# A change to a kernel

A Trainium2 kernel in Tile for eight cores. Each change is traced through the code before it is run; then its result is given, and at the end why.

## The inputs

From the reference program:

~~~python
D_MODEL = 1024
BATCH = 1
SEQ = 128
DEPTH = 2
DEC_BATCH = 1
DEC_SEQ = 1024
PAST_LEN = 256
GRID_W = 64
N_MIXERS = 2
N_GLA_LAYERS = (DEPTH + N_MIXERS - 1) // N_MIXERS
N_FNET_LAYERS = DEPTH // N_MIXERS
GLA_HEADS = 4
GLA_QK = D_MODEL // 2
GLA_V = D_MODEL
GLA_DK = GLA_QK // GLA_HEADS
GLA_DV = GLA_V // GLA_HEADS
GATE_RANK = 16
GATE_TAU = 16.0
CHUNK = 64
GLA_IN = 2 * GLA_QK + 2 * GLA_V + 2 * GATE_RANK
FNET_GROUPS = 4
FNET_GW = D_MODEL // FNET_GROUPS
FFN_DIM = 2816
CONV_W = 3
EPS = 1e-6
kernel_name = "hybrid_gla_fnet_diffusion_step"
_drawn_inputs = setup_float32
def setup_float32(seed: int = 0) -> dict:
    key = jax.random.key(0)
    ks = jax.random.split(key, 24)
    f32 = jnp.float32
    nrm = lambda k, shape, s: jax.random.normal(k, shape, f32) * s
    D = D_MODEL
    return {
        'x_prompt': nrm(ks[0], (BATCH, SEQ, D), 1.0),
        'x_sample': nrm(ks[1], (DEC_BATCH, DEC_SEQ, D), 1.0),
        'state_gla': nrm(ks[2], (DEC_BATCH, N_GLA_LAYERS, 2, GLA_HEADS, GLA_DK, GLA_DV), 0.5),
        'c': nrm(ks[3], (DEC_BATCH, D), 1.0),
        'c_ctx': nrm(ks[4], (D,), 1.0),
        'norm_mix_g': 1.0 + nrm(ks[5], (DEPTH, D), 0.02),
        'norm_ffn_g': 1.0 + nrm(ks[6], (DEPTH, D), 0.02),
        'w_mod': nrm(ks[7], (DEPTH, D, 6 * D), 0.5 * D ** -0.5),
        'b_mod': nrm(ks[8], (DEPTH, 6 * D), 0.02),
        'gla_w_in': nrm(ks[9], (N_GLA_LAYERS, D, GLA_IN), D ** -0.5),
        'gla_w_g2': nrm(ks[10], (N_GLA_LAYERS, 2, GATE_RANK, GLA_QK), GATE_RANK ** -0.5),
        'gla_b_g': nrm(ks[11], (N_GLA_LAYERS, 2, GLA_QK), 0.1),
        'gla_norm_g': 1.0 + nrm(ks[12], (N_GLA_LAYERS, GLA_DV), 0.02),
        'gla_w_o': nrm(ks[13], (N_GLA_LAYERS, GLA_V, D), GLA_V ** -0.5),
        'fnet_w_in': nrm(ks[14], (N_FNET_LAYERS, D, D), D ** -0.5),
        'fnet_w_o': nrm(ks[15], (N_FNET_LAYERS, D, D), D ** -0.5),
        'ffn_w_up': nrm(ks[16], (DEPTH, D, 2 * FFN_DIM), D ** -0.5),
        'ffn_conv_w': nrm(ks[17], (DEPTH, CONV_W, FFN_DIM), CONV_W ** -0.5),
        'ffn_conv_b': nrm(ks[18], (DEPTH, FFN_DIM), 0.02),
        'ffn_w_down': nrm(ks[19], (DEPTH, FFN_DIM, D), FFN_DIM ** -0.5),
        'final_norm_g': 1.0 + nrm(ks[20], (D,), 0.02),
    }
def setup_float32(seed=0):
    import zlib
    import numpy as np
    out = dict(_drawn_inputs(seed))
    spreads = {}
    factors = {'state_gla': 8.0,
     'norm_ffn_g': 7.225,
     'gla_norm_g': 8.0,
     'ffn_conv_b': 8.0,
     'final_norm_g': 2.946}
    for name, (base, spread) in spreads.items():
        noise = np.random.default_rng([zlib.crc32(name.encode()), seed]).standard_normal(out[name].shape)
        drawn = base * np.exp(spread * noise) if base else spread * noise
        out[name] = __import__('jax').numpy.asarray(drawn.astype(out[name].dtype))
    for name, factor in factors.items():
        out[name] = (out[name] * factor).astype(out[name].dtype)
    return out
def setup_inputs():
    return {k: jnp.asarray(v).astype(jnp.bfloat16) for k, v in setup_float32(0).items()}
~~~

## The kernel

This version passes the check below. Parts that the changes do not touch are left out, as marked.

~~~python
import numpy as np
import ml_dtypes
from concourse import bass, mybir
BF = mybir.dt.bfloat16
F32 = mybir.dt.float32
OP = mybir.AluOpType
AF = mybir.ActivationFunctionType
AX = mybir.AxisListType
ALL = [list(range(8))]
C8 = ("core_a", "core_b", "hbm")
T = 144
FB = [(0, 128), (128, 128), (256, 96)]
def input_shard_spec():
    return {
        "x_prompt": (None, C8, None),
        "x_sample": (None, C8, None),
        "state_gla": (None, None, None, ("core_a", "core_b"), None, "hbm"),
        "c": (None, C8),
        "c_ctx": (C8,),
        "w_mod": (None, C8, None),
        "ffn_conv_w": (None, None, C8),
        "ffn_conv_b": (None, C8),
        "ffn_w_down": (None, C8, None),
    }
def _tables():
# ... lines 26 to 31 left out
    sb = ((p[:, None] >= np.arange(16)[None, :]) & (p[:, None] < 16)).astype(np.float64)
# ... lines 33 to 45 left out
    for par in range(2):
        a2 = 2 * np.pi * ((t[:, None] * (2 * m + par)[None, :]) % 1024) / 1024
        for cs, fn in enumerate((np.cos, np.sin)):
            v = (fn(a2) / 32).reshape(4, 128, 8, 2, 32).transpose(1, 0, 3, 2, 4).reshape(128, 4, 2, 256)
            big[:, :, :, par, cs, :] = v
    return small.astype(ml_dtypes.bfloat16), big.reshape(128, 8192).astype(ml_dtypes.bfloat16)
def kernel(tc, ins, outs):
    nc = tc.nc
    V, S, P, G = nc.vector, nc.scalar, nc.tensor, nc.gpsimd
    ET = mybir.EngineType
    small_np, big_np = _tables()
    small_d = nc.inline_tensor(small_np)
    big_d = nc.inline_tensor(big_np)
    pid = nc.partition_id()
    SYNC = mybir.DependencyInfo(mybir.DependencyClass.Sync, mybir.DependencyReason.DATA)
    with tc.sbuf_pool(name="sb", bufs=1) as sp, tc.psum_pool(name="ps", bufs=8) as pp, \
            tc.manual_schedule(engines={ET.PE, ET.Activation, ET.DVE, ET.SP}):
        def sb(shape, dt=BF, name=None, tag=None, bufs=1):
            return sp.tile(shape, dt, name=name, tag=tag or name, bufs=bufs)
        def ps(dt=F32):
            return pp.tile([128, 512 if dt == F32 else 1024], dt, name="ps", tag="ps")
        def ld(out, in_, eng=None, after=None):
            i = (eng or nc.sync).dma_start(out=out, in_=in_)
            if after is not None:
                tc.add_manual_dep(i.ins, after.ins.name, SYNC)
            return i
        chain = []
        st = {}
        def ldc(out, in_, n=3):
            i = ld(out, in_, after=chain[-n] if len(chain) >= n else None)
            chain.append(i)
            return i
        def coll(dst, src, pat, kind):
            with tc.collective(replica_groups=ALL, shared_outs=[dst], sems=1) as cc:
                (recv,) = cc.sems
                inc = cc.remote_dma_broadcast_einops(dst, src, remote_sem=recv, **{kind: pat})
                cc.wait_inc(recv, inc, acquire=[dst])
        def coll_n(dsts, srcs, kw):
            with tc.collective(replica_groups=ALL, shared_outs=list(dsts), sems=len(dsts)) as cc:
                inc = [cc.remote_dma_broadcast_einops(d, s_, remote_sem=m, **kw) for d, s_, m in zip(dsts, srcs, cc.sems)]
                for d, n, m in zip(dsts, inc, cc.sems):
                    cc.wait_inc(m, n, acquire=[d])
        A2A = {"rearrange": "R p S f -> S p R f"}
        AGP = {"repeat": "R p f -> S p R f"}
        def a2a(dst, src):
            coll(dst, src, "R p S f -> S p R f", "rearrange")
        def ag(dst, src):
            coll(dst, src, "R p f -> S p R f", "repeat")
        def warm(n):
            if n <= 0:
                return
            p = ps()
            for _ in range(n):
                P.matmul(p[:, 0:512], cst[:, 128:256], cst[:, 0:512], start=True, stop=True)
        def TT(o, a, b, op):
            return V.tensor_tensor(o, a, b, op)
        NLE = "natural_log_exp_and_others"
        SIL = "silu_and_others"
        cst = sb([128, small_np.shape[1]], BF, "cst")
        xl = sb([128, 1024], BF, "xl", tag="act", bufs=3)
        xc = sb([16, 1024], BF, "xc", tag="og")
        craw = sb([128, 2], BF, "craw")
        vrows = sb([128, 128], BF, "vrows")
        vrows2 = sb([10, 128], BF, "vrows2")
        cwr = sb([8, 352], BF, "cwr", tag="tmp")
        wm0 = sb([128, 6144], BF, "wm0")
        wqk = sb([128, 8, 1056], BF, "wqk")
        wv = sb([128, 8, 1024], BF, "wv")
        wr = sb([128, 8, 1024], BF, "wr")
        wo = sb([128, 8, 1024], BF, "wo")
        w2 = sb([33, 1024], BF, "w2", tag="A")
        s0 = sb([128, 2, 128], BF, "s0")
        epst = sb([128, 1], F32, "epst")
        V.memset(epst[:], 1e-6)
        V.memset(w2[:], 0.0)
        G1 = sb([128, 5632], BF, "G1", tag="wu")
        vct = sb([128, 1024], BF, "vct")
        ksct = G1[:, 3200:4224].rearrange("p (a t) -> p a t", a=8)
# ... lines 124 to 129 left out
        ld(craw[:, 0:1], ins["c"][0].rearrange("(p a) -> p a", a=1), nc.scalar)
        S.preload_act_table_set(SIL)
        ld(craw[:, 1:2], ins["c_ctx"][:].rearrange("(p a) -> p a", a=1))
        ld(wm0[:, 0:2048], ins["w_mod"][0, :, 0:2048])
# ... lines 134 to 153 left out
        S.activation(sc[:], craw[:], AF.Silu)
        S.preload_act_table_set(NLE)
        MOD = sb([128, 96, 2], F32, "MOD")
        BM = sb([128, 128], F32, "BM")
# ... lines 158 to 160 left out
        def mods_part(b0, b1, w, cs):
            p = ps()
            for b in range(b0, b1):
                P.matmul(p[:, (b - b0) * 2:(b - b0) * 2 + 2], w[:, (b % 48) * 128 - cs:(b % 48) * 128 + 128 - cs], sc[:], start=True, stop=True)
            return V.tensor_copy(mp[:, b0:b1, :].rearrange("p a b -> p (a b)"), p[:, 0:(b1 - b0) * 2])
        def mods_ag(b0, b1):
            n = (b1 - b0) * 2
            ag(mall[:, :, 0:n], mp[:, b0:b1, :].rearrange("p a b -> p (a b)"))
        def mods_sum(b0, b1):
            n = (b1 - b0) * 2
            mv = MOD[:, b0:b1, :].rearrange("p a b -> p (a b)")
            V.tensor_reduce(mv, mall[:, :, 0:n].rearrange("p r f -> p f r"), AX.X, OP.add)
            TT(MOD[:, b0:b1, :], MOD[:, b0:b1, :], BM[:, b0:b1].unsqueeze(2).to_broadcast([128, b1 - b0, 2]), OP.add)
# ... lines 174 to 213 left out
        def rstd_of(sqv, w, out, n=1024.0):
            p = ps()
            for k in range(8):
                P.matmul(p[:, 0:w], ones, sqv[:, k, :], start=(k == 0), stop=(k == 7))
            S.activation(out, p[:, 0:w], AF.Ln, bias=epst[:], scale=1.0 / n)
            S.activation(out, out, AF.Exp, scale=-0.5)
        def gain(l, j, goff):
            g = sb([128, 8, 2], F32, f"G{l}{j}")
            b0 = l * 48 + (j + 1) * 8
            V.scalar_tensor_tensor(g[:], MOD[:, b0:b0 + 8, :], 1.0, BM[:, goff:goff + 8].unsqueeze(2).to_broadcast([128, 8, 2]), OP.add, OP.mult)
            b1 = l * 48 + j * 8
            return g, MOD[:, b1:b1 + 8, :]
        g, bb = gain(0, 0, 96)
        hT = sb([128, 8, T], BF, "h")
# ... lines 228 to 232 left out
        TT(hT[:, :, 128:144], hct[:], bb[:, :, 1:2].to_broadcast([128, 8, 16]), OP.add)
        def proj(w, c0, rhs, nb, evict, group=2, wd=T):
            for b in range(0, nb, group):
                p = ps()
                for i in range(group):
                    for k in range(8):
                        P.matmul(p[:, i * wd:(i + 1) * wd], w[:, k, c0 + (b + i) * 128:c0 + (b + i + 1) * 128], rhs(k), start=(k == 0), stop=(k == 7))
                evict(b, p)
        p = ps()
# ... lines 242 to 251 left out
        gm = sb([128, 8 * T], F32, "gm", tag="xg")
        gl_ = sb([128, 8 * T], F32, "gl_", tag="yrA")
        PP = sb([128, 2, 4 * T + 1], F32, "PP", tag="u")
        V.memset(PP[:, 0, 0:1], 0.0)
        V.memset(PP[:, 1, 0:1], 0.0)
        for z in range(2):
            for i0 in (0, 2):
                p = ps()
                for i in range(2):
                    s = z * 4 + i0 + i
                    P.matmul(p[:, i * T:(i + 1) * T], w2[:, s * 128:(s + 1) * 128], glr[:], start=True, stop=True)
                c0, c1 = (z * 4 + i0) * T, (z * 4 + i0 + 2) * T
                S.activation(gl_[:, c0:c1], p[:, 0:2 * T], AF.Abs)
# ... lines 265 to 271 left out
        KS = G1[:, 1152:2176].rearrange("p (a t) -> p a t", a=8)
        kst = G1[:, 2176:3200].rearrange("p (a t) -> p a t", a=8)
        El = G1[:, 4224:5248].rearrange("p (a t) -> p a t", a=8)
        KSC = G1[:, 5248:5376].rearrange("p (a t) -> p a t", a=8)
        hk = lambda k: hT[:, k, :]
        f2 = lambda ap: ap.rearrange("p a t -> p (a t)")
        proj(wqk, 512, hk, 4, lambda b, p: S.copy(f2(qk[:, 4 + b:6 + b, :]), p[:, 0:2 * T]))
        DD1 = sb([128, 2, 8, 128], F32, "DD1", tag="HA")
        DD2 = sb([128, 2, 8, 128], F32, "DD2", tag="HB")
# ... lines 281 to 284 left out
        EAB = sb([128, 4, 8, 128], BF, "EAB", tag="yrB")
# ... lines 286 to 289 left out
        QS = sb([128, 8, 128], BF, "QS", tag="act", bufs=3)
        W3 = sb([128, 3072], BF, "W3", tag="wd")
        QD, KD, XL = (W3[:, i * 1024:(i + 1) * 1024].rearrange("p (a t) -> p a t", a=8) for i in range(3))
        QC = sb([128, 8, 16], BF, "QC")
        KDC = sb([128, 8, 16], BF, "KDC")
        r16 = 1.0 / 16
        PSz = [PP[:, z, 0:576].rearrange("p (s t) -> p s t", t=T) for z in range(2)]
        PIz = [PP[:, z, 1:577].rearrange("p (s t) -> p s t", t=T) for z in range(2)]
        bc = lambda ap, n: ap.to_broadcast([128, 4, n])
        zsl = [slice(0, 4), slice(4, 8)]
        ql, kl = qk[:, 0:4, 0:128], qk[:, 4:8, 0:128]
        qc, kc = qk[:, 0:4, 128:144], qk[:, 4:8, 128:144]
        M_ = lambda o, a, b: TT(o, a, b, OP.mult)
        vt = sb([128, 1024], BF, "vt", tag="act", bufs=3)
        def vproj(b):
            p = ps()
            for i in range(2):
                for k in range(8):
                    P.matmul(p[:, i * T:(i + 1) * T], wv[:, k, (b + i) * 128:(b + i + 1) * 128], hT[:, k, :], start=(k == 0), stop=(k == 7))
            S.copy(f2(vT[:, b:2 + b, :]), p[:, 0:2 * T])
        def GD(z):
            zs, X, PS_, PI_ = zsl[z], (PIz if z == 0 else PSz)[z], PSz[z], PIz[z]
            GT = lambda o, a, b: G.tensor_tensor(o, a, b, OP.subtract)
            for i in range(2):
                GT(Dd[:, zs, 64 * i:64 * i + 64], X[:, :, 64 * i:64 * i + 64], bc(PI_[:, :, 64 * i + 31:64 * i + 32], 64))
            GT(Dl[:, zs, :], X[:, :, 0:128], bc(PI_[:, :, 63:64], 128))
            if z == 1:
                GT(D2[:, zs, :], X[:, :, 0:128], bc(PI_[:, :, 127:128], 128))
                GT(Dc2[:, zs, :], X[:, :, 128:144], bc(PI_[:, :, 143:144], 16))
            else:
                GT(D1[:, zs, :], X[:, :, 0:128], bc(PS_[:, :, 0:1], 128))
                GT(Dc1[:, zs, :], X[:, :, 128:144], bc(PS_[:, :, 128:129], 16))
        for z in range(2):
            zs, X, PS_, PI_ = zsl[z], (PIz if z == 0 else PSz)[z], PSz[z], PIz[z]
            zc = slice(z * 4 * T, (z + 1) * 4 * T)
            V.tensor_tensor_scan(PP[:, z, 1:577], gm[:, zc], gl_[:, zc], 0.0, OP.add, OP.subtract)
            if z == 0:
# ... lines 327 to 333 left out
                vproj(4)
            else:
                TT(D1[:, zs, :], X[:, :, 0:128], bc(PS_[:, :, 0:1], 128), OP.subtract)
                TT(Dc1[:, zs, :], X[:, :, 128:144], bc(PS_[:, :, 128:129], 16), OP.subtract)
# ... lines 338 to 352 left out
        for b in range(8):
            P.transpose(pv[:, b * 128:(b + 1) * 128], vT[:, b, 0:128], ident)
        S.copy(vt[:, 0:512], pv[:, 0:512])
        S.copy(vt[:, 512:1024], pv[:, 512:1024])
        S.activation(dec[:], dec[:], AF.Exp, scale=r16)
        pkc = ps(BF)
# ... lines 359 to 361 left out
        for b in range(8):
            P.transpose(pvc[0:16, b * 128:(b + 1) * 128], vT[:, b, 128:144], ident)
        Us2 = sb([128, 2, 8, 130], F32, "Us2", tag="ysA")
        Ur2 = sb([128, 2, 8, 130], F32, "Ur2", tag="ysB")
        UsL32, UsC32, UrL32, UrC32 = Us2[:, 0], Us2[:, 1], Ur2[:, 0], Ur2[:, 1]
# ... lines 367 to 370 left out
        for h in range(4):
            p = ps()
            for z in range(2):
                P.matmul(p[:, z * 256:(z + 1) * 256], kst[:, 4 * z + h, :], vt[:, h * 256:(h + 1) * 256], start=True, stop=True)
            o = UsL[:, 2 * h:2 * h + 2, 0:256].rearrange("p a (z d) -> p z a d", z=2)
            i = p[:].rearrange("p (z a d) -> p z a d", z=2, a=2)
            ev = (S.copy if h % 2 == 0 else V.tensor_copy)(o, i)
        a2a(UrL32, UsL32)
        ld(wm0[:, 2048:5120], ins["w_mod"][0, :, 2048:5120], after=ev)
        ld(wo[:, :, 0:256], wov[:, :, 0:256])
# ... lines 381 to 383 left out
        V.tensor_scalar(Dc2[:, 4:8, :], Dc2[:, 4:8, :], 1280.0, None, OP.min)
        S.copy(f2(ksct[0:16]), pkc[0:16, :])
        S.copy(vct[0:16, :], pvc[0:16, :])
        S.copy(xT[:, :, 0:128], px[:].rearrange("p (k t) -> p k t", k=8))
# ... lines 388 to 390 left out
        RS = sb([128, 8, T], BF, "RS")
        proj(wr, 0, hk, 8, lambda b, p: rsb.append(p))
        S.activation(Ep, Dd, AF.Exp, scale=r16)
        S.activation(Em, Dd, AF.Exp, scale=-r16)
# ... lines 395 to 406 left out
        def chain_step(ch, c, eng=V):
            src, dst, u = (c, c + 1, c) if ch % 2 == 0 else (8 - c, 7 - c, 7 - c)
            eng.scalar_tensor_tensor(Sh[ch][:, dst, :], Sh[ch][:, src, :], dcv[ch // 2][:, u, ch % 2:ch % 2 + 1], (UrL, UrC)[ch // 2][:, u, (ch % 2) * 128:(ch % 2) * 128 + 128], OP.mult, OP.add)
# ... lines 410 to 412 left out
        for n in (3, 2, 2):
# ... lines 414 to 419 left out
            c0 += n
        a2a(Sall[:, 0], SsL)
        S.activation(E1[:, 0:4, :], D1[:, 0:4, :], AF.Exp, scale=r16)
        S.activation(E2[:, 4:8, :], D2[:, 4:8, :], AF.Exp, scale=-r16)
# ... lines 424 to 434 left out
        def ctx_chain(c0, c1):
            for c in range(c0, c1):
                for ch in range(2, 4):
                    chain_step(ch, c)
            st["cc"] = V.tensor_copy(SsC[:, c0:c1, 0:128], Sh[2][:, c0:c1, :])
            V.tensor_copy(SsC[:, 8 - c1:8 - c0, 128:256], Sh[3][:, 9 - c1:9 - c0, :])
        A = sb([128, 8, 128], BF, "A")
# ... lines 442 to 444 left out
        for z in range(2):
            p = ps()
            for h in range(4):
                s = 4 * z + h
                P.matmul(p[:, h * 128:(h + 1) * 128], KD[:, s, :], QD[:, s, :], start=True, stop=True)
            for h in range(4):
                s = 4 * z + h
                P.matmul(p1[:, s * 64:(s + 1) * 64], XL[:, s, :], XL[:, s, 64:128] if z == 0 else XL[:, s, 0:64], start=True, stop=True)
            evA = TT(A[:, 4 * z:4 * z + 4, :], p[:].rearrange("p (h t) -> p h t", h=4), mask[z].unsqueeze(1).to_broadcast([128, 4, 128]), OP.mult)
        ld(wo[:, :, 512:768], wov[:, :, 512:768], after=evA)
        ld(wo[:, :, 768:1024], wov[:, :, 768:1024])
        p1v = p1[:].rearrange("p (s t) -> p s t", s=8)
        S.copy(A[0:64, 0:4, 64:128], p1v[0:64, 0:4])
        V.tensor_copy(A[64:128, 4:8, 0:64], p1v[64:128, 4:8])
        warm(5)
        S.preload_act_table_set(SIL)
        for i in range(4):
            S.activation(f2(RS[:, 2 * i:2 * i + 2, :]), rsb[i][:, 0:2 * T], AF.Silu)
        M_(QS[:, z0, :], ql, E1[:, z0, :])
        evq = M_(QS[:, z1, :], ql, E2[:, z1, :])
        def ctx_prep():
            M_(QC[:, z0, :], qc, Ec1[:, z0, :])
            M_(QC[:, z1, :], qc, Ec2[:, z1, :])
            M_(KDC[:, z0, :], kc, Ecd[:, z0, :])
            M_(KDC[:, z1, :], kc, Ecd[:, z1, :])
        def ctx_qk():
            p = ps()
            for s in range(8):
                P.matmul(p[0:16, s * 16:(s + 1) * 16], KDC[:, s, :], QC[:, s, :], start=True, stop=True)
            for z in range(2):
                TT(Ac[0:16, 4 * z:4 * z + 4, :], p[0:16, 64 * z:64 * z + 64].rearrange("p (h t) -> p h t", h=4), mask16[z][0:16].unsqueeze(1).to_broadcast([16, 4, 16]), OP.mult)
# ... lines 476 to 487 left out
        HALF = ((0, 64), (64, 80), (64, 64), (128, 16), (64, 40), (104, 40))
        PARTS = (((0, 64, 0),), ((0, 64, 0), (64, 80, 1)), ((0, 64, 0),), ((0, 16, 1),), ((0, 40, 0),), ((0, 24, 0), (24, 40, 1)))
        orstd = sb([128, 4, T], F32, "orstd")
        def o_mm(gr):
            c0, w = HALF[gr]
            p = ps()
            vv, AA, qq, ss, cc = (vct, Ac, QC, SaC, 0) if gr == 3 else (vt, A, QS, SaL, c0)
            for blk in range(8):
                h = blk // 2
                o = p[:, blk * w:(blk + 1) * w]
                for z in range(2):
                    P.matmul(o, vv[:, blk * 128:(blk + 1) * 128], AA[:, 4 * z + h, cc:cc + w], start=(z == 0), stop=False)
                for z in range(2):
                    P.matmul(o, ss[:, blk, z * 128:(z + 1) * 128], qq[:, 4 * z + h, cc:cc + w], start=False, stop=(z == 1))
            pv = p[:, 0:8 * w].rearrange("p (b t) -> p b t", b=8)
            return pv
        def o_sq(gr, pv):
            c0, w = HALF[gr]
            S.activation(osq[:, :, c0:c0 + w], pv, AF.Square)
        def o_norm(gr):
            c0, w = HALF[gr]
            p = ps()
            for h in range(4):
                for a in range(2):
                    P.matmul(p[:, h * w:(h + 1) * w], ones, osq[:, 2 * h + a, c0:c0 + w], start=(a == 0), stop=(a == 1))
            rv = orstd[:, :, c0:c0 + w]
            S.activation(rv, p[:, 0:4 * w].rearrange("p (h t) -> p h t", h=4), AF.Ln, bias=epst[:], scale=1.0 / 256)
            S.activation(rv, rv, AF.Exp, scale=-0.5)
        def o_mul(gr, pv):
            c0, w = HALF[gr]
            ot = sb([128, 8, 80], F32, "ot", tag="tmp")
            for a in range(2):
                TT(ot[:, a:8:2, 0:w], pv[:, a:8:2, :], orstd[:, :, c0:c0 + w], OP.mult)
            TT(og[:, :, c0:c0 + w], ot[:, :, 0:w], RS[:, :, c0:c0 + w], OP.mult)
        def gadd(hf, d0, nd, pv, l, j, vsq=False):
            c0, w = HALF[hf]
            tmp = sb([128, 8, 80], F32, "tmp")
            gt = MOD[:, l * 48 + j * 8 + d0:l * 48 + j * 8 + d0 + nd, :]
            for a, b, g in PARTS[hf]:
                TT(tmp[:, 0:nd, a:b], pv[:, :, a:b], gt[:, :, g:g + 1].to_broadcast([128, nd, b - a]), OP.mult)
            xv = xT[:, d0:d0 + nd, c0:c0 + w]
            st["ev"] = TT(xv, tmp[:, 0:nd, 0:w], xv, OP.add)
            if vsq:
                TT(sq[:, d0:d0 + nd, c0:c0 + w], xv, xv, OP.mult)
            else:
                S.activation(sq[:, d0:d0 + nd, c0:c0 + w], xv, AF.Square)
        def proj_half(hf, w_, src, evict, part=None):
            c0, w = HALF[hf]
            nd = 8 if w <= 40 else 4
            for d0 in (range(0, 8, nd) if part is None else (4 * part,) if nd == 4 else (0,) if part == 0 else ()):
                p = ps()
                for i in range(nd):
                    for k in range(8):
                        P.matmul(p[:, i * w:(i + 1) * w], w_[:, k, (d0 + i) * 128:(d0 + i + 1) * 128], src[:, k, c0:c0 + w] if src.shape[2] == T else src[:, k, :], start=(k == 0), stop=(k == 7))
                evict(d0, nd, p[:, 0:nd * w].rearrange("p (d t) -> p d t", d=nd))
        def norm_half(hf, gb, dst, w0=4, w1=0, mid=None):
# ... lines 544 to 555 left out
            for a, b, q in PARTS[hf]:
                st["hC"] = TT(dst[:, :, a:b], xgv[:, :, a:b], bb[:, :, q:q + 1].to_broadcast([128, 8, b - a]), OP.add)
        def hhalf(hf):
            return sb([128, 8, HALF[hf][1]], BF, f"h{'AB'[hf]}", tag=("vct", "hB")[hf])
        def ffn_in(hf, gb, w0, w1):
            hh = hhalf(hf)
            norm_half(hf, gb, hh, w0, w1)
            w = HALF[hf][1]
            H = sb([128, 8, 8 * w], BF, f"H{'AB'[hf]}", tag=f"H{'AB'[hf]}")
            ag(H[:], f2(hh[:]))
            return H[:].rearrange("p r (k t) -> p r k t", k=8)
        def load_up(l, after=None):
            wu = sb([128, 8, 2, 352], BF, f"wu{l}", tag="wu")
            src = ins["ffn_w_up"][l].rearrange("(k p) n -> p k n", p=128)
            ld(wu[:, :, 0, :], src[:, :, bass.ds(pid * 352, 352)], after=after)
            ld(wu[:, :, 1, :], src[:, :, bass.ds(pid * 352 + 2816, 352)])
            return wu
        def load_down(l):
            wd = sb([128, 3, 1024], BF, f"wd{l}", tag="wd")
            ld(wd[:, 0:2, :], ins["ffn_w_down"][l, 0:256].rearrange("(b p) n -> p b n", p=128))
            ld(wd[0:96, 2, :], ins["ffn_w_down"][l, 256:352, :])
            return wd
        wu0 = load_up(0, evq)
        h0 = sb([128, 1152], BF, "h0", tag="h")
        HB0 = sb([128, 5120], BF, "HB0", tag="HB")
        HA0 = sb([128, 4096], BF, "HA0", tag="HA")
        Hs = {0: HA0[:], 2: HB0[:, 0:4096], 3: HB0[:, 4096:5120]}
        hs = {0: h0[:, 0:512], 2: h0[:, 512:1024], 3: h0[:, 1024:1152]}
        Hk = {g: Hs[g].rearrange("p (r k t) -> p r k t", r=8, k=8) for g in Hs}
        hv = {g: hs[g].rearrange("p (k t) -> p k t", k=8) for g in hs}
        def ffn0_ag(g):
            ag(Hs[g].rearrange("p (r f) -> p r f", r=8), hs[g])
        def uc_mm():
            for h in range(4):
                p = ps()
                for z in range(2):
                    P.matmul(p[:, z * 256:(z + 1) * 256], ksct[:, 4 * z + h, :], vct[:, h * 256:(h + 1) * 256], start=True, stop=True)
                pu.append(p)
        pu = []
        pvA = o_mm(0)
        o_sq(0, pvA)
        S.preload_act_table_set(NLE)
        uc_mm()
        o_norm(0)
# ... lines 600 to 605 left out
        for h in range(4):
            o = UsC[:, 2 * h:2 * h + 2, 0:256].rearrange("p a (z d) -> p z a d", z=2)
            S.copy(o, pu[h][:].rearrange("p (z a d) -> p z a d", z=2, a=2))
        a2a(UrC32, UsC32)
        ld(wm0[:, 5120:6144], ins["w_mod"][0, :, 5120:6144])
        warm(1)
# ... lines 612 to 617 left out
        gb0 = gain(0, 3, 112)
        ga = lambda g: lambda d0, nd, pv: gadd(g, d0, nd, pv, 0, 2)
        proj_half(0, wo, og, ga(0))
        norm_half(0, gb0, hv[0], 0, 4, lambda: o_mul(2, pvB))
        ffn0_ag(0)
        V.memset(Sh[2][:, 0, :], 0.0)
# ... lines 624 to 626 left out
        fov = ins["fnet_w_o"][0].rearrange("(k p) n -> p k n", p=128)
        ld(fo[:, :, 0:512], fov[:, :, 0:512], after=st["cc"])
        proj_half(2, wo, og, ga(2))
        norm_half(2, gb0, hv[2], 5, 2, lambda: ctx_chain(2, 4))
        ffn0_ag(2)
        ctx_chain(4, 8)
        ctx_prep()
        a2a(Sall[:, 1], SsC)
        S.copy(fin[:, 0:128], Sh[2][:, 8, :])
        S.copy(fin[:, 128:256], Sh[3][:, 0, :])
        gate = []
        epst2 = ssq[:, 0:1]
        def cwb(l, b):
            n = FB[b][1]
            return [BM2[0:n, 10 + b * 8 + l * 3 + t:11 + b * 8 + l * 3 + t] for t in range(3)] + [BM2[0:n, 16 + b * 8 + l:17 + b * 8 + l]]
        def up_mm(wu, b, w, rhs, out):
            o, n = FB[b]
            for k in range(8):
                P.matmul(out[0:n], wu[:, k, w, o:o + n], rhs(k), start=(k == 0), stop=(k == 7))
        def conv_lat(l, b, p):
            n = FB[b][1]
            w0, w1, w2_, cb_ = cwb(l, b)
            act = sb([128, 8, 64], F32, "act", tag="act", bufs=3)
            src = p[0:n, :].rearrange("p (r t) -> p r t", t=64)
            dst = act[0:n]
            st["cv"] = S.activation(dst, src, AF.Identity, bias=cb_, scale=w1)
            V.scalar_tensor_tensor(dst[:, :, 1:64], src[:, :, 0:63], w0, dst[:, :, 1:64], OP.mult, OP.add)
            V.scalar_tensor_tensor(dst[:, :, 0:63], src[:, :, 1:64], w2_, dst[:, :, 0:63], OP.mult, OP.add)
            return act
        def fin_lat(b, act, pg, u):
            n = FB[b][1]
            sa = sb([128, 8, 64], BF, "sa", bufs=2)
            S.activation(sa[0:n], act[0:n], AF.Silu)
            TT(u[0:n, b, :, 0:64], sa[0:n], pg[0:n, :].rearrange("p (r t) -> p r t", t=64), OP.mult)
        def up_lat(l, wu, H, u, bs=(0, 1, 2)):
            for b in bs:
                pa, pg = ps(), ps()
                up_mm(wu, b, 0, lambda k: H[:, :, k, 0:64], pa)
                up_mm(wu, b, 1, lambda k: H[:, :, k, 0:64], pg)
                fin_lat(b, conv_lat(l, b, pa), pg, u)
        def up_ctx(l, wu, H):
            bk = []
            cb = sb([128, 3, 130], F32, "cb", tag="act", bufs=3)
            actc = sb([128, 3, 128], F32, "actc", tag="act", bufs=3)
            V.memset(cb[:, :, 0:130:129], 0.0)
            for b in range(3):
                n = FB[b][1]
                w0, w1, w2_, cb_ = cwb(l, b)
                p = ps()
                for w in range(2):
                    up_mm(wu, b, w, lambda k: H[:, :, k, :], p[:, w * 128:(w + 1) * 128])
                bk.append(p)
                S.copy(cb[0:n, b, 1:129], p[0:n, 0:128])
                S.activation(actc[0:n, b], cb[0:n, b, 1:129], AF.Identity, bias=cb_, scale=w1)
            return bk, actc, cb
        def conv_ctx(l, actc, cb):
            for b in range(3):
                n = FB[b][1]
                w0, w1, w2_, cb_ = cwb(l, b)
                ac, c = actc[0:n, b], cb[0:n, b]
                V.scalar_tensor_tensor(ac, c[:, 0:128], w0, ac, OP.mult, OP.add)
                V.scalar_tensor_tensor(ac, c[:, 2:130], w2_, ac, OP.mult, OP.add)
        def fin_ctx(bk, actc, u):
            sac = sb([128, 3, 128], BF, "sac", tag="sa", bufs=2)
            S.activation(sac[:, 0:2], actc[:, 0:2], AF.Silu)
            S.activation(sac[0:96, 2], actc[0:96, 2], AF.Silu)
            for b in range(3):
                n = FB[b][1]
                TT(u[0:n, b, :, 64:80], sac[0:n, b].rearrange("p (r t) -> p r t", t=16), bk[b][0:n, 128:256].rearrange("p (r t) -> p r t", t=16), OP.mult)
        def down_d(wd, uv, d, dst, e):
            w = uv.shape[3]
            p = ps()
            for b, (o, n) in enumerate(FB):
                P.matmul(p[:, 0:8 * w], wd[0:n, b, d * 128:(d + 1) * 128], uv[0:n, b], start=(b == 0), stop=(b == 2))
            e(dst, p[:, 0:8 * w].rearrange("p (r t) -> p r t", t=w))
        def sum_pe(gr, yr, l):
            w = HALF[gr][1]
            p = ps()
            for r in range(8):
                P.matmul(p[:, 0:8 * w], ident, yr[:, r, :], start=(r == 0), stop=(r == 7))
            gadd(gr, 0, 8, p[:, 0:8 * w].rearrange("p (d t) -> p d t", d=8), l, 5)
        def sum_tree(yr, d0, l):
            t2 = sb([128, 2, 256], F32, "t2", tag="act", bufs=3)
            TT(yr[:, 0:4], yr[:, 0:4], yr[:, 4:8], OP.add)
            TT(t2[:], yr[:, 0:2], yr[:, 2:4], OP.add)
            TT(t2[:, 0], t2[:, 0], t2[:, 1], OP.add)
            gadd(0, d0, 4, t2[:, 0].rearrange("p (d t) -> p d t", d=4), l, 5, True)
        def new_u():
            U = sb([128, 3456], BF, "u", tag="u")
            return U[:, 0:1536].rearrange("p (b r t) -> p b r t", b=3, r=8), U[:, 1536:3456].rearrange("p (b r t) -> p b r t", b=3, r=8)
        def ffn(l, wu, wd, uA, uB, HC, pre_sum, norm):
            bk, actc, cb = up_ctx(l, wu, HC)
            pre_sum()
            YSA = sb([128, 2, 8, 256], BF, "YSA", tag="ysA")
            YRA = sb([128, 2, 8, 256], BF, "YRA", tag="yrA")
            YSB = sb([128, 2, 8, 320], BF, "YSB", tag="ysB")
            YRB = sb([128, 2, 8, 320], BF, "YRB", tag="yrB")
            for d in range(8):
                down_d(wd, uA, d, YSA[:, d // 4, :, (d % 4) * 64:(d % 4) * 64 + 64], S.copy if d % 2 else V.tensor_copy)
                if d == 0:
                    conv_ctx(l, actc, cb)
                if d == 1:
                    fin_ctx(bk, actc, uB)
                if d % 4 == 3:
                    a2a(YRA[:, d // 4], YSA[:, d // 4])
            S.preload_act_table_set(NLE)
            for d in range(16):
                g = d // 8
                down_d(wd, uB[:, :, :, 40 * g:40 * g + 40], d % 8, YSB[:, g, :, (d % 8) * 40:(d % 8) * 40 + 40], S.copy)
                if d % 8 == 7:
                    a2a(YRB[:, g], YSB[:, g])
                if d == 1:
                    sum_tree(YRA[:, 0], 0, l)
                if d == 6:
                    sum_tree(YRA[:, 1], 4, l)
            r0 = norm(0)
            sum_pe(4, YRB[:, 0], l)
            r0(0)
            st["evB"] = st["ev"]
            if l == 0:
                load_tab()
            r4 = norm(4)
            sum_pe(5, YRB[:, 1], l)
            r0(1)
            r5 = norm(5)
            r4(0)
            r4(1)
            r5(0)
            r5(1)
        fw = sb([128, 8, 1024], BF, "fw", tag="wqk")
        wm1 = sb([128, 6144], BF, "wm1", tag="wr")
        fall = sb([128, 8, 256], BF, "fall", tag="yrB")
        def mid_up0():
            ld(wm1[:], ins["w_mod"][1], after=st["cv"])
            ld(fw[:], ins["fnet_w_in"][0].rearrange("(k p) n -> p k n", p=128))
        def mid_up1():
            st["wd"] = load_down(0)
            state_out()
            ld(fo[:, :, 512:1024], fov[:, :, 512:1024], after=st["hC"])
        def load_tab():
            tab = sb([128, 4, 2, 2, 2, 256], BF, "tab", tag="wo")
            st["tab"] = tab
            tv = tab[:].rearrange("p a b c d e -> p (a b c d e)")
            for i in range(2):
                ld(tv[:, 4096 * i:4096 * i + 4096], big_d[:, 4096 * i:4096 * i + 4096], after=st["evB"] if i == 0 else None)
            ld(cst[:, 544:1824], small_d[:, 544:1824])
        def state_out():
            for z in range(2):
                for h in range(4):
                    ld(outs[2][0, 0, z, h].rearrange("k (a d) -> k a d", a=2), fall[:, 2 * h:2 * h + 2, z * 128:(z + 1) * 128])
        def mid_down0():
            mods_part(40, 48, wm0, 0)
            mods_part(48, 96, wm1, 0)
            mods_ag(40, 96)
        def pre_sum0():
            mods_sum(40, 96)
            st["gb"] = gain(1, 0, 104)
            st["gb2"] = gain(1, 3, 120)
        ur = []
        ub = {}
        def fnet_norm(g):
            if g == 0:
                hh = hhalf(0)
                ub[0] = sb([128, 8, 104], BF, "us0", tag="h")
                ur.append(sb([128, 8, T], BF, "ur", tag="og"))
            elif g == 4:
                st["h45"] = sb([128, 2, 8, 40], BF, "h45", tag="hB")
                hh = st["h45"][:, 0]
            else:
                hh = st["h45"][:, 1]
            norm_half(g, st["gb"], hh, 0, 3 if g == 5 else 0)
            def rest(part):
                if g == 5 and part == 0:
                    ub[5] = sb([128, 8, 40], BF, "us5", tag="orstd")
                u_ = ub[5][:] if g == 5 else ub[0][:, :, HALF[g][0]:HALF[g][0] + HALF[g][1]]
                proj_half(g, fw, hh, lambda d0, nd, pv: S.copy(u_[:, d0:d0 + nd, :], pv), part)
                if part == 0:
                    return
                if g == 4:
                    a2a(ur[0][:, :, 0:104], ub[0][:])
                if g == 5:
                    warm(7)
                    a2a(ur[0][:, :, 104:144], u_)
            return rest
        uA, uB = new_u()
        Ha = lambda k: Hk[0][:, :, k, :]
        pg, ac = [], []
        def upa(b, w):
            p = ps()
            up_mm(wu0, b, w, Ha, p)
            if w:
                pg.append(p)
            else:
                ac.append(conv_lat(0, b, p))
        upa(0, 0)
        upa(0, 1)
        ag(fall[:], fin[:])
        upa(1, 0)
        mid_up0()
        ctx_qk()
        upa(1, 1)
        upa(2, 0)
        pvC = o_mm(3)
        o_sq(3, pvC)
        upa(2, 1)
        o_norm(3)
        o_mul(3, pvC)
        pa, pgb = ps(), ps()
        up_mm(wu0, 0, 0, lambda k: Hk[2][:, :, k, :], pa)
        proj_half(3, wo, og, ga(3))
        up_mm(wu0, 0, 1, lambda k: Hk[2][:, :, k, :], pgb)
        norm_half(3, gb0, hv[3], 0)
        ffn0_ag(3)
        mid_up1()
        mid_down0()
        S.preload_act_table_set(SIL)
        for b in range(3):
            fin_lat(b, ac[b], pg[b], uA)
        fin_lat(0, conv_lat(0, 0, pa), pgb, uB)
        up_lat(0, wu0, Hk[2], uB, (1,))
        up_lat(0, wu0, Hk[2], uB, (2,))
        ffn(0, wu0, st["wd"], uA, uB, Hk[3], pre_sum0, fnet_norm)
        ur, tab = ur[0], st["tab"]
        uc = sb([128, 128], BF, "uc", tag="QC")
        V.tensor_copy(uc[:].rearrange("p (r t) -> p r t", t=16), ur[:, :, 128:144])
        nid = sb([128, 128], BF, "nid", tag="Ec1")
        V.tensor_scalar(nid[:], ident, -1.0, None, OP.mult)
        uab = sb([128, 2, 512], BF, "uab", tag="A")
        uct = sb([128, 128], BF, "uct", tag="KDC")
        for sg, mt in enumerate((ident, nid[:])):
            p = ps()
            for r in range(4):
                P.matmul(p[:, r * 128:(r + 1) * 128], ur[:, r, 0:128], ident, start=True, stop=False)
                P.matmul(p[:, r * 128:(r + 1) * 128], ur[:, 4 + r, 0:128], mt, start=False, stop=True)
            (V.tensor_copy if sg else S.copy)(uab[:, sg, :], p[:])
        pt2 = ps(BF)
        P.transpose(pt2[:, 0:128], uc[:], ident)
        warm(2)
        VS0 = sb([128, 8, 2, 64], BF, "VS0", tag="ysA")
        VS1 = sb([128, 8, 2, 80], BF, "VS1", tag="ysB")
        VR0 = sb([128, 8, 2, 64], BF, "VR0", tag="yrA")
        VR1 = sb([128, 8, 2, 80], BF, "VR1", tag="yrB")
        f3 = lambda ap: ap.rearrange("p r a t -> p r (a t)")
        for hf, VS, VR in ((0, VS0, VR0), (1, VS1, VR1)):
            for cs_ in range(2):
                p = ps()
                for par in range(2):
                    for t in range(4):
                        P.matmul(p[:, par * 256:par * 256 + 256], uab[:, par, t * 128:(t + 1) * 128], tab[:, t, hf, par, cs_, :], start=(t == 0), stop=(t == 3))
                ev = (V.tensor_copy if cs_ else S.copy)(VS[:, :, cs_, 0:64].rearrange("p r (j a) -> p a r j", a=2), p[:].rearrange("p (a r j) -> p a r j", a=2, r=8))
            a2a(f3(VR[:]), f3(VS[:]))
            if hf == 0:
                S.copy(uct[:], pt2[:, 0:128])
                for cs_ in range(2):
                    p = ps()
                    P.matmul(p[:, 0:128], uct[:], (cxT, sxT)[cs_], start=True, stop=True)
                    V.tensor_copy(VS1[:, :, cs_, 64:80], p[:, 0:128].rearrange("p (r t) -> p r t", t=16))
        fT = sb([128, 8, T], BF, "fT", tag="RS")
        def chdft(hf, VR):
            c0, w = HALF[hf]
            for g0 in ((0,) if hf == 0 else (0, 2)):
                ng = 4 if hf == 0 else 2
                p = ps()
                for gi in range(ng):
                    for o in range(2):
                        n = 0
                        for tb, cs_ in ((ccT, 0), (scT, 1)):
                            for c in range(2):
                                P.matmul(p[:, (gi * 2 + o) * w:(gi * 2 + o + 1) * w], tb[:, c, o * 128:(o + 1) * 128], VR[:, 2 * (g0 + gi) + c, cs_, :], start=(n == 0), stop=(n == 3))
                                n += 1
                pv = p[:, 0:2 * ng * w].rearrange("p (b t) -> p b t", t=w)
                S.copy(fT[:, 2 * g0:2 * g0 + 2 * ng, c0:c0 + w], pv)
        wu1 = load_up(1, ev)
        wd1 = load_down(1)
        warm(4)
        chdft(0, VR0)
        proj_half(0, fo, fT, lambda d0, nd, pv: gadd(0, d0, nd, pv, 1, 2))
        chdft(1, VR1)
        HA1 = ffn_in(0, st["gb2"], 0, 0)
        proj_half(1, fo, fT, lambda d0, nd, pv: gadd(1, d0, nd, pv, 1, 2))
        HB1 = ffn_in(1, st["gb2"], 4, 2)
        S.preload_act_table_set(SIL)
        def final(hf):
            c0, w = HALF[hf]
            if hf == 0:
                yT = hhalf(0)
            elif hf == 4:
                st["h45"] = sb([128, 2, 8, 40], BF, "y45", tag="hB")
                yT = st["h45"][:, 0]
            else:
                yT = st["h45"][:, 1]
            xgv = xg2[:, :, c0:c0 + w]
            TT(xgv, xT[:, :, c0:c0 + w], BM2[:, 0:8].unsqueeze(2).to_broadcast([128, 8, w]), OP.mult)
            rs = sb([128, T], F32, "rstd", bufs=2)
            rstd_of(sq[:, :, c0:c0 + w], w, rs[:, 0:w])
            TT(yT[:, :, :], xgv, rs[:, 0:w].unsqueeze(1).to_broadcast([128, 8, w]), OP.mult)
            yl = sb([64, 2, 512], BF, f"yl{hf}", tag={0: "og", 4: "RS", 5: "h"}[hf])
            ya = sb([w, 2, 8, 512], BF, f"ya{hf}", tag={0: "wv", 4: "wqk", 5: "wr"}[hf])
            def rest(part):
                if part:
                    return
                for i in range(2):
                    pt = ps(BF)
                    for k in range(4):
                        P.transpose(pt[0:w, k * 128:(k + 1) * 128], yT[:, 4 * i + k, :], ident)
                    (V.tensor_copy if i else S.copy)(yl[0:w, i], pt[0:w, 0:512])
                coll_n([ya[:, i] for i in range(2)], [yl[0:w, i] for i in range(2)], AGP)
                nl = 24 if hf == 5 else w
                for i in range(2):
                    ov = outs[1][0].rearrange("(r p) d -> p r d", p=128)
                    ld(ov[c0:c0 + nl, :, 512 * i:512 * i + 512], ya[0:nl, i])
                    if hf == 5:
                        ld(outs[0][0].rearrange("(r p) d -> p r d", p=16)[:, :, 512 * i:512 * i + 512], ya[24:40, i])
            return rest
        uA1, uB1 = new_u()
        up_lat(1, wu1, HA1, uA1)
        up_lat(1, wu1, HB1, uB1)
        ffn(1, wu1, wd1, uA1, uB1, HB1[:, :, :, 64:80], lambda: None, final)
~~~

## The check

Each version is built for the chip and then run in the instruction-level simulator with its race detector on. The run must end, and the outputs must be finite and agree with the reference within bounds. A version can fail by a data race, a semaphore race, a deadlock, NaN or inf, wrong values, a read of memory that it has not written, or a refusal by the build. The simulator fills memory that was never written with NaN and refuses most reads of bytes that still belong to an earlier tile. Tile gives a tile its slot at its first write; tiles of one tag take their slots in the order in which the code first writes them, while other ready work may be reordered; a deadlock over slots is found when the kernel is built. The race detector takes semaphore waits and drains, with what follows from them, as order. Queue order serves between TensorE's matmuls and transposes, except in the row-tile case below; on another engine it does not order a compute instruction's write after an earlier compute instruction's read, whatever the distance. It also counts as data races, when nothing orders them, two engines on one PSUM bank and 32-partition quadrant, reads included; two matmuls from different row tiles of one tiling mode into one bank and quadrant; and two Pool instructions in which different Q7 cores both read or both write the same 16 partitions, the cores being counted from each operand's start partition. A wait on an engine's compute instruction covers its earlier compute instructions. Most reads of SBUF or PSUM bytes last written under another tensor's name are refused, padding included.

## Change 1, to the kernel above

~~~diff
--- before.py
+++ after.py
@@ -82,7 +82,7 @@
                 cc.wait_inc(recv, inc, acquire=[dst])
         def coll_n(dsts, srcs, kw):
             with tc.collective(replica_groups=ALL, shared_outs=list(dsts), sems=len(dsts)) as cc:
-                inc = [cc.remote_dma_broadcast_einops(d, s_, remote_sem=m, **kw) for d, s_, m in zip(dsts, srcs, cc.sems)]
+                inc = [cc.remote_dma_broadcast_einops(d, s_, remote_sem=m, **k) for d, s_, m, k in zip(dsts, srcs, cc.sems, kw)]
                 for d, n, m in zip(dsts, inc, cc.sems):
                     cc.wait_inc(m, n, acquire=[d])
         A2A = {"rearrange": "R p S f -> S p R f"}
@@ -714,40 +714,43 @@
         def new_u():
             U = sb([128, 3456], BF, "u", tag="u")
             return U[:, 0:1536].rearrange("p (b r t) -> p b r t", b=3, r=8), U[:, 1536:3456].rearrange("p (b r t) -> p b r t", b=3, r=8)
-        def ffn(l, wu, wd, uA, uB, HC, pre_sum, norm):
+        def down_A(wd, uA):
+            YSA = sb([128, 2, 8, 256], BF, "YSA", tag="ysA")
+            YRA = sb([128, 2, 8, 256], BF, "YRA", tag="yrA")
+            for d in range(8):
+                down_d(wd, uA, d, YSA[:, d // 4, :, (d % 4) * 64:(d % 4) * 64 + 64], V.tensor_copy if d % 4 == 1 else S.copy)
+                if d % 4 == 3:
+                    a2a(YRA[:, d // 4], YSA[:, d // 4])
+            return YRA
+        def ffn(l, wu, wd, YRA, uB, HC, pre_sum, norm):
             bk, actc, cb = up_ctx(l, wu, HC)
             pre_sum()
-            YSA = sb([128, 2, 8, 256], BF, "YSA", tag="ysA")
-            YRA = sb([128, 2, 8, 256], BF, "YRA", tag="yrA")
             YSB = sb([128, 2, 8, 320], BF, "YSB", tag="ysB")
             YRB = sb([128, 2, 8, 320], BF, "YRB", tag="yrB")
-            for d in range(8):
-                down_d(wd, uA, d, YSA[:, d // 4, :, (d % 4) * 64:(d % 4) * 64 + 64], S.copy if d % 2 else V.tensor_copy)
+            for d in range(16):
+                g = d // 8
+                down_d(wd, uB[:, :, :, 40 * g:40 * g + 40], d % 8, YSB[:, g, :, (d % 8) * 40:(d % 8) * 40 + 40], S.copy)
                 if d == 0:
                     conv_ctx(l, actc, cb)
                 if d == 1:
                     fin_ctx(bk, actc, uB)
-                if d % 4 == 3:
-                    a2a(YRA[:, d // 4], YSA[:, d // 4])
-            S.preload_act_table_set(NLE)
-            for d in range(16):
-                g = d // 8
-                down_d(wd, uB[:, :, :, 40 * g:40 * g + 40], d % 8, YSB[:, g, :, (d % 8) * 40:(d % 8) * 40 + 40], S.copy)
-                if d % 8 == 7:
-                    a2a(YRB[:, g], YSB[:, g])
-                if d == 1:
-                    sum_tree(YRA[:, 0], 0, l)
-                if d == 6:
+                    S.preload_act_table_set(NLE)
                     sum_tree(YRA[:, 1], 4, l)
-            r0 = norm(0)
+                if d == 7:
+                    a2a(YRB[:, 0], YSB[:, 0])
+                if d == 11:
+                    r0 = norm(0)
+            tail = norm(-1, YRB[:, 1], YSB[:, 1])
+            if not tail:
+                a2a(YRB[:, 1], YSB[:, 1])
+            r0(0)
+            r0(1)
             sum_pe(4, YRB[:, 0], l)
-            r0(0)
             st["evB"] = st["ev"]
             if l == 0:
                 load_tab()
             r4 = norm(4)
             sum_pe(5, YRB[:, 1], l)
-            r0(1)
             r5 = norm(5)
             r4(0)
             r4(1)
@@ -784,7 +787,9 @@
             st["gb2"] = gain(1, 3, 120)
         ur = []
         ub = {}
-        def fnet_norm(g):
+        def fnet_norm(g, *a):
+            if g < 0:
+                return False
             if g == 0:
                 hh = hhalf(0)
                 ub[0] = sb([128, 8, 104], BF, "us0", tag="h")
@@ -844,8 +849,10 @@
             fin_lat(b, ac[b], pg[b], uA)
         fin_lat(0, conv_lat(0, 0, pa), pgb, uB)
         up_lat(0, wu0, Hk[2], uB, (1,))
+        YRA0 = down_A(st["wd"], uA)
         up_lat(0, wu0, Hk[2], uB, (2,))
-        ffn(0, wu0, st["wd"], uA, uB, Hk[3], pre_sum0, fnet_norm)
+        sum_tree(YRA0[:, 0], 0, 0)
+        ffn(0, wu0, st["wd"], YRA0, uB, Hk[3], pre_sum0, fnet_norm)
         ur, tab = ur[0], st["tab"]
         uc = sb([128, 128], BF, "uc", tag="QC")
         V.tensor_copy(uc[:].rearrange("p (r t) -> p r t", t=16), ur[:, :, 128:144])
@@ -906,7 +913,10 @@
         proj_half(1, fo, fT, lambda d0, nd, pv: gadd(1, d0, nd, pv, 1, 2))
         HB1 = ffn_in(1, st["gb2"], 4, 2)
         S.preload_act_table_set(SIL)
-        def final(hf):
+        def final(hf, *a):
+            if hf < 0:
+                st["tailB"] = a
+                return True
             c0, w = HALF[hf]
             if hf == 0:
                 yT = hhalf(0)
@@ -930,7 +940,10 @@
                     for k in range(4):
                         P.transpose(pt[0:w, k * 128:(k + 1) * 128], yT[:, 4 * i + k, :], ident)
                     (V.tensor_copy if i else S.copy)(yl[0:w, i], pt[0:w, 0:512])
-                coll_n([ya[:, i] for i in range(2)], [yl[0:w, i] for i in range(2)], AGP)
+                if hf == 0:
+                    coll_n([st["tailB"][0]] + [ya[:, i] for i in range(2)], [st["tailB"][1]] + [yl[0:w, i] for i in range(2)], [A2A, AGP, AGP])
+                else:
+                    coll_n([ya[:, i] for i in range(2)], [yl[0:w, i] for i in range(2)], [AGP, AGP])
                 nl = 24 if hf == 5 else w
                 for i in range(2):
                     ov = outs[1][0].rearrange("(r p) d -> p r d", p=128)
@@ -940,5 +953,9 @@
             return rest
         uA1, uB1 = new_u()
         up_lat(1, wu1, HA1, uA1)
-        up_lat(1, wu1, HB1, uB1)
-        ffn(1, wu1, wd1, uA1, uB1, HB1[:, :, :, 64:80], lambda: None, final)
+        up_lat(1, wu1, HB1, uB1, (0,))
+        YRA1 = down_A(wd1, uA1)
+        up_lat(1, wu1, HB1, uB1, (1,))
+        sum_tree(YRA1[:, 0], 0, 1)
+        up_lat(1, wu1, HB1, uB1, (2,))
+        ffn(1, wu1, wd1, YRA1, uB1, HB1[:, :, :, 64:80], lambda: None, final)
~~~

### Trace

1. The diff, hunk by hunk.
- `coll_n`: `**kw` becomes `**k`, zipped from a list. One pattern and one semaphore of `cc.sems` per destination.
- `down_A(wd, uA)`: new. It takes over YSA (tag ysA), YRA (tag yrA), eight `down_d` PSUM tiles and two a2a.
- `ffn`: takes YRA instead of uA. One loop of 16 over uB; `conv_ctx` at d=0; `fin_ctx`, the NLE preload and `sum_tree(YRA[:, 1], 4, l)` at d=1; a2a of half 0 at d=7; `norm(0)` at d=11. Then `tail`, `r0(0)`, `r0(1)`, `sum_pe(4)`. The first `sum_tree` leaves `ffn`.
- `fnet_norm(g, *a)`: returns False for g<0.
- Layer 0 call site: `down_A` between up_lat blocks 1 and 2, then `sum_tree(YRA0[:, 0], 0, 0)`, then `ffn`.
- `final(hf, *a)`: stores `st["tailB"]` and returns True for hf<0.
- `final`'s `rest`: three transfers for hf=0, two otherwise.
- Layer 1 call site: up_lat blocks 0, `down_A`, 1, `sum_tree(YRA1[:, 0], 0, 1)`, 2, then `ffn`.

2. `coll_n`. For hf=0 the lists have three destinations, three sources and `[A2A, AGP, AGP]`; `sems=len(dsts)` is 3. Both call sites pass lists of equal length, so zip drops nothing. The A2A member is YRB[:, 1] from YSB[:, 1], each [128, 8, 320]: the operands that `a2a(YRB[:, g], YSB[:, g])` used with the same pattern. Each transfer has its own semaphore and its own `wait_inc(m, n, acquire=[d])`. The call `tail = norm(-1, YRB[:, 1], YSB[:, 1])` comes after d=15, so the last YSB eviction precedes the transfer in the code, and `sum_pe(5, YRB[:, 1], l)` comes after `r0(0)`, which issues it. The merged collective closes.

3. `down_A`. d=0 evicts through S.copy to YSA[:, 0, :, 0:64], d=1 through V, d=2 and 3 through S; d=3 sends YSA[:, 0]. d=7 sends YSA[:, 1]. It reads uA, all three blocks of which are written by `fin_lat(b, ac[b], pg[b], uA)` (layer 0) or `up_lat(1, wu1, HA1, uA1)` (layer 1) before it. `st["wd"]` is set in `mid_up1()`, earlier still. Block 2 has 96 rows in both operands, `wd[0:n, b, ...]` and `uv[0:n, b]`, so unwritten rows are not touched.

4. Tag act, three slots, layer 0. The order is ac[0], ac[1], ac[2], the act of Hk[2] block 0, block 1, block 2, then t2 of the moved sum_tree, cb, actc, t2 of the second sum_tree. Does the last t2 wait on something behind it? Its slot is that of the first t2, whose last reader is the `gadd` multiply, long before on VectorE. `fin_ctx`, the last reader of actc, is also coded before it. No cycle.
Layer 1: acts of HA1 0, 1, 2, HB1 0, 1, t2, act of HB1 2, cb, actc, t2. The last t2 replaces the act of block 2, which its `fin_lat` has read. Closed.

5. The uB loop. At d=0 the moving operand is `uB[:, :, :, 0:40]`, latent columns only; `fin_ctx` writes 64:80 at d=1; the group g=1, columns 40:80, starts at d=8. The context columns are therefore written before any read. The Silu calls of `fin_ctx` precede the NLE preload. PSUM holds bk (three tiles) plus one tile per down_d until d=1: four of eight banks.

6. `sum_tree(YRA0[:, 0], 0, 0)`, operand by operand. YRA0[:, 0] is acquired by its collective. `yr[:, 0:4]` is updated in place, t2 written, then `gadd(0, d0, 4, ..., l, 5, True)` with l=0, d0=0, nd=4, j=5. Inside, `gt = MOD[:, l * 48 + j * 8 + d0:l * 48 + j * 8 + d0 + nd, :]` is MOD[:, 40:44, :]. For PARTS[0] = ((0, 64, 0),) the multiply reads gt[:, :, 0:1]. Question: who writes MOD[:, 40:44] before this?

7. The printed writers of MOD are the two instructions of `mods_sum(b0, b1)`. For blocks 40 on the call is `mods_sum(40, 96)`, in `pre_sum0`. That function is not called at the layer 0 site; it is passed to `ffn` and runs there as `pre_sum()` after `up_ctx`. The code now reads
`sum_tree(YRA0[:, 0], 0, 0)`
`ffn(0, wu0, st["wd"], YRA0, uB, Hk[3], pre_sum0, fnet_norm)`
so the multiply by MOD[:, 40:44] precedes the reduction that produces it. Before the change both sum_trees ran inside the down loops, after `pre_sum()`.

8. Can reordering or an earlier fill save it? VectorE is among the engines of `manual_schedule`, and the order written is also the dependency order: the later write becomes a write after this read. `mid_down0()` ran before, but it fills only `mp` and, by `mods_ag(40, 96)`, `mall`. Blocks 40 to 47 come from columns 5120:6144 of wm0, loaded after the UrC32 a2a, and their matmuls are in `mid_down0`. No earlier sum could hold the value. Some calls on lower blocks sit in left-out lines; an early memset of MOD there is not shown. MOD has its own tag with one slot and no earlier tenant, so bytes of blocks 40 to 43 have never been written and hold NaN.

9. Consequence. The multiply into tmp[:, 0:4, 0:64] takes in unwritten bytes.

10. The remaining places. Layer 1: `gadd` with l=1, j=5 reads MOD[:, 88:92], inside 40:96 and written in layer 0, so `sum_tree(YRA1[:, 0], 0, 1)` is in order. The second layer 0 sum_tree reads MOD[:, 44:48] after `pre_sum()`. `norm(0)` at d=11 reads xT and sq for all eight blocks, after both sum_trees in the code, and `st["gb"]` set by `pre_sum0`. `r0(0)` and `r0(1)` issue both halves of `proj_half(0, fw, ...)`; `ub[0]` columns 0:64 are complete before `r4` sends 0:104. The inside of `norm_half` is partly left out and carries no weight here.

11. Weighing. No build refusal, slot cycle or race was found in the collective, the tags or the PSUM count. The fault of steps 6 to 8 is certain on every schedule: a gate vector read before its only printed writer. The read of never-written memory comes before any NaN. The forecast is a failure by an unwritten read, with NaN as the alternative name for the same event.

Verdict before the run: it reads memory that it has not written, or goes out of bounds (chance of passing: 4 in 100).

### Result

The version read memory that it had not written, or went out of bounds.

~~~text
concourse.bass_interp.WorkerFailure: Worker process crashed during simulation: 3 (exit code 1), 5 (exit code 1), 6 (exit code 1), 7 (exit code 1)
Worker 3 raised RuntimeError: Attempt to read data for sbuf tensor MOD_152 (id: 25) accessed memory that's uninitialized
(The other workers' errors are in this exception's `raised`, and on stderr.)
~~~

## Trying a fix

Steps 6 to 8 found this fault: the uninitialized sbuf tensor `MOD_152` that worker 3 reports is `MOD`, read at blocks 40:44 by `sum_tree(YRA0[:, 0], 0, 0)`. The repair must run `pre_sum0` once before that call; this keeps the early sum. Layer 1 needs nothing.

~~~diff
--- before.py
+++ after.py
@@ -852,6 +852,7 @@
         YRA0 = down_A(st["wd"], uA)
         up_lat(0, wu0, Hk[2], uB, (2,))
+        pre_sum0()
         sum_tree(YRA0[:, 0], 0, 0)
-        ffn(0, wu0, st["wd"], YRA0, uB, Hk[3], pre_sum0, fnet_norm)
+        ffn(0, wu0, st["wd"], YRA0, uB, Hk[3], lambda: None, fnet_norm)
         ur, tab = ur[0], st["tab"]
         uc = sb([128, 128], BF, "uc", tag="QC")
~~~

`mods_sum(40, 96)` now writes MOD[:, 40:96] before both layer 0 sums. Its gather was issued in `mid_down0()`, so no wait on later work arises. The two gain tiles have their own tags and the order in tag act is unchanged. What remains is a second fault hidden behind the first, perhaps in the three-transfer collective or in the left-out lines of `norm_half`; the operands printed for these look sound, so a pass is likely. Chance of passing: 86 in 100.

The patched version passed the check.

The run confirms that `pre_sum0()` ahead of the first layer 0 `sum_tree` is enough under the check; the patched version was not run on a chip. The patch cures the fault and keeps the early sum. It gives up some overlap on VectorE: the adds of the first layer 0 `sum_tree`, which need no gate, and the memset of `cb` in `up_ctx` now follow the wait for the gathered gates. Another place, not run, is directly after `mid_down0()`, with an earlier wait on VectorE.

## Why change 1 failed

A value must be written before its first reader in the code. In a manually scheduled engine's order, a write coded later can only be held behind the read. `mods_part` and `mods_ag` fill only `mp` and `mall`, so the gather alone supplies no gate. Before the change `ffn` called `pre_sum()` ahead of both sums, and that order protected them.

A chip would be harmed too (not run): by the code's dataflow the gate would be whatever SBUF held, and columns 0 to 63 of the first four blocks of the latent residual would be wrong unless those bytes happened to equal the gates.

The trace in hindsight. The forecast was right. Steps 6 and 7 decided it. The result settles the doubt of step 8 about an early memset in left-out lines: none covered all the bytes read. That step, and step 10 on `norm_half`, touched unprinted lines and said so. Step 5 counts one `down_d` tile at a time; with those of d=0 and d=1 both live beside the three of bk, five of the eight banks are in use, which still fits. The trace named no second fault, and the patched version showed none.

To carry over. When a consumer is moved out of a function to ahead of its call, list every tensor it reads, gates and scales included, and check that each writer is coded before the new place. A writer may still sit inside that function, here behind a callback passed as an argument.
